# A change to a kernel

A Trainium2 kernel in raw Bass. Each change is traced through the code before it is run; then its result is given, and at the end why.

## The inputs

From the reference program:

~~~python
D_MODEL = 1024
BATCH = 1
SEQ = 512
DEPTH = 2
DEC_BATCH = 8
DEC_SEQ = 4
PAST_LEN = 4096
PAGE_SIZE = 128
N_MIXERS = 2
N_LRU = (DEPTH + 1) // 2
N_GDN = DEPTH // 2
CONV_W = 4
LRU_WIDTH = D_MODEL
LRU_BLOCKS = 4
LRU_BW = LRU_WIDTH // LRU_BLOCKS
LRU_C = 8.0
GDN_HEADS = 8
GDN_DK = 128
GDN_DV = 128
GDN_QK = GDN_HEADS * GDN_DK
GDN_VW = GDN_HEADS * GDN_DV
GDN_CONV_DIM = 2 * GDN_QK + GDN_VW
GDN_IN_DIM = GDN_CONV_DIM + GDN_VW + 2 * GDN_HEADS
GDN_CHUNK = 64
MEM_LEN = 256
XA_HEADS = 4
XA_HD = D_MODEL // XA_HEADS
D_FF = 3 * D_MODEL
N_EXPERTS = 8
TOP_K = 2
D_FF_EXPERT = D_FF // 2
DN_ALPHA = (2 * DEPTH) ** 0.25
DN_BETA = (8 * DEPTH) ** -0.25
LN_EPS = 1e-5
RMS_EPS = 1e-6
kernel_name = "hybrid_rglru_gdn_memxattn_decode_step"
~~~

The reference program's inputs, by name, type and shape:

~~~text
x_prompt: float32 [1, 512, 1024]
x_sample: float32 [8, 4, 1024]
mem_prompt: float32 [1, 256, 1024]
state_lru_h: float32 [1, 8, 1024]
state_lru_conv: float32 [1, 8, 3, 1024]
state_gdn_s: float32 [1, 8, 8, 128, 128]
state_gdn_conv: float32 [1, 8, 3, 3072]
cache_mem_k: float32 [2, 8, 256, 4, 256]
cache_mem_v: float32 [2, 8, 256, 4, 256]
ln_g: float32 [2, 3, 1024]
ln_b: float32 [2, 3, 1024]
xa_wq: float32 [2, 1024, 1024]
xa_wk: float32 [2, 1024, 1024]
xa_wv: float32 [2, 1024, 1024]
xa_wo: float32 [2, 1024, 1024]
lru_w_in: float32 [1, 1024, 2048]
lru_conv_w: float32 [1, 4, 1024]
lru_conv_b: float32 [1, 1024]
lru_gate_w: float32 [1, 4, 256, 512]
lru_gate_b: float32 [1, 4, 512]
lru_lambda: float32 [1, 1024]
lru_w_out: float32 [1, 1024, 1024]
gdn_w_in: float32 [1, 1024, 4112]
gdn_conv_w: float32 [1, 4, 3072]
gdn_a_log: float32 [1, 8]
gdn_dt_bias: float32 [1, 8]
gdn_norm_g: float32 [1, 128]
gdn_w_out: float32 [1, 1024, 1024]
ffn_w_gu: float32 [1, 1024, 6144]
ffn_w_down: float32 [1, 3072, 1024]
moe_router: float32 [1, 1024, 8]
moe_w_gu: float32 [1, 8, 1024, 3072]
moe_w_down: float32 [1, 8, 1536, 1024]
~~~

## The kernel

This version passes the check below. Parts that the changes do not touch are left out, as marked.

~~~python
import concourse.bass as bass
from concourse import mybir
from contextlib import ExitStack
P = 128
D, KT = 1024, 8
TP, NB, TS = 512, 8, 4
NS = NB * TS
T = TP + NS
HT = T // 2
CW, HIST = 4, 3
EXTP = HIST + TP
SEG = HIST + TS
EXT = EXTP + NB * SEG
CONV = EXT - HIST
NL, NLN = 2, 6
XH, XD, MEM, MT = 4, 256, 256, 2
GH, C, NC = 8, 128, 4
# ... lines 18 to 24 stand in the diff
CAPS = (208, 192, 168, 160, 144, 136, 128, 128)
CMAX = max(CAPS)
BASE = tuple(sum(CAPS[:r]) for r in range(8))
# ... lines 28 to 34 left out
RING, PAIRS = 3, NB
SLOTS = 16 + 8 + 4 * 8 + HALVES * 36 + GH * 4 + 8 + 4 * 8 + NE * 36
# ... lines 37 to 45 left out
_COLS = [("lcw", 8 * 4), ("lcb", 8), ("lgb", 16), ("lam", 8), ("h0", 64), ("lhist", 192),
         ("lng", 48), ("lnb", 48), ("gcw", 96), ("ng", 1), ("router", 64), ("wba", 128),
         ("dtb", 1), ("alog", 1), ("eps5", 1), ("eps6", 1), ("iota", 8)]
# ... lines 49 to 53 left out
_TABS = [("ident", 128), ("ones", 128), ("mincl", 128), ("levels", LEVELS * 128), ("smincl", 32), ("smask", NB)]
# ... lines 55 to 59 left out
class Serial:
    def __init__(self, eng, sem):
        self.eng, self.sem, self.base, self.k, self.total = eng, sem, 0, 0, 0
    def __call__(self, ins, sem=None, val=None):
        if sem is None:
# ... lines 65 to 71 left out
def repeat(eng, n, body, chain=None, inner=None):
    if chain is None:
        body(0)
        if n > 1:
            with eng.Fori(1, n) as i:
                body(i)
        return
    start, before = chain.base + chain.k, chain.total
    chain.base, chain.k = start, 0
    body(0)
    length = chain.total - before
    if inner is not None:
        eng.sem_inc(inner, 1)
    if n > 1:
        with eng.Fori(1, n) as i:
            chain.base, chain.k = start + i * length, 0
            body(i)
    chain.base, chain.k, chain.total = start + n * length, 0, before + n * length
def ge(eng, sem, val):
    if isinstance(val, int) and val <= 0:
        return
    eng.wait_ge(sem, val)
def trunk(nc, I, O):
    F, R = mybir.dt.float32, mybir.dt.float32r
    ALU, ACT, AX = mybir.AluOpType, mybir.ActivationFunctionType, mybir.AxisListType
    MUL, ADD, SUB = ALU.mult, ALU.add, ALU.subtract
    ds = bass.ds
    with ExitStack() as ctx:
        def sb(name, shape, dt=F):
            return ctx.enter_context(nc.sbuf_tensor(name, shape, dt))
        def sem(name):
            return ctx.enter_context(nc.semaphore(name))
# ... lines 104 to 106 left out
        xh = sb("xh", [P, KT, T], R)
        xl = sb("xl", [P, KT, T], R)
# ... lines 109 to 118 left out
        lnsq = sb("lnsq", [P, 2, T])
        lnr = sb("lnr", [P, T])
        ps = ctx.enter_context(nc.psum_tensor("ps", [P, 8, 512], F))
# ... lines 122 to 140 left out
        def pc(name, a=0, b=None):
            lo, hi = PO[name]
            return par[:, lo + a:(hi if b is None else lo + b)]
        def tc(name, a=0, b=None):
            lo, hi = TO[name]
            return tab[:, lo + a:(hi if b is None else lo + b)]
        ident, ones = tc("ident"), tc("ones")
        def pair(i):
            return ps[:, 2 * i:2 * i + 2, 0:HT]
        def two(v):
            return v.rearrange("p (h c) -> p h c", h=2)
# ... lines 152 to 154 left out
        dve_chain, act_chain = sem("dve_chain"), sem("act_chain")
# ... lines 156 to 161 left out
        lru_ext, lru_conv = sem("lru_ext"), sem("lru_conv")
        lru_gate_full, lru_gate_ev = sem("lru_gate_full"), sem("lru_gate_ev")
        lru_gelu, lru_act, lru_dve, lru_y, lru_yh = (sem("lru_gelu"), sem("lru_act"), sem("lru_dve"),
# ... lines 165 to 171 stand in the diff
        mem_in, kv_ev = sem("mem_in"), sem("kv_ev")
        q_ev, c_in, c_used = sem("q_ev"), [sem(f"c_in{i}") for i in range(RING)], sem("c_used")
        ss_pe, ss_act, ss_dve = sem("ss_pe"), sem("ss_act"), sem("ss_dve")
# ... lines 175 to 180 left out
        f_silu, f_h, f_hh, f_hl, f_y = sem("f_silu"), sem("f_h"), sem("f_hh"), sem("f_hl"), sem("f_y")
# ... lines 182 to 236 left out
        S_MOE = S_O[1] + 8
# ... lines 238 to 244 left out
        def landed(l, i):
            per = (PAIRS - i % RING + RING - 1) // RING
# ... lines 247 to 321 left out
        def _(sp):
# ... lines 323 to 364 left out
            for r in range(NE):
                e = sp.value_load(R_ki[0:1, r:r + 1], min_val=0, max_val=NE - 1)
                for q in range(36):
                    slot = S_MOE + 36 * r + q
                    j = slot % RAW
                    sp.wait_ge(w_used, slot + 1 - RAW)
# ... lines 371 to 374 left out
        def _(pool):
            nc.gpsimd.memset(flat(lnsq)[:, 0:D], 0.0).then_inc(zeroed, 1)
# ... lines 377 to 444 left out
        def _(pe):
            mm = nc.tensor.matmul
            def lin_steps(slot, direct, par_, i, ah, al, fresh=None, per=6, signals=(ln_xh, ln_xl)):
                pe.wait_ge(w_split, slot + (1 - direct))
                c = 0
                for n, (w, a) in enumerate(((wh, ah), (wl, ah), (wh, al))):
                    for k in range(KT):
                        if fresh is not None and n != 1:
                            pe.wait_ge(signals[n // 2], fresh + k + 1)
                        for h in range(2):
                            last = mm(ps[:, 2 * i + h, 0:HT], w[:, par_, k, :], a[:, k, h * HT:(h + 1) * HT],
                                      start=(n == 0 and k == 0), stop=(n == 2 and k == KT - 1))
                            c += 1
                            if c == 6 * KT:
                                last.then_inc(w_used, 1)
                            if c % per == 0:
                                yield
            def lin_tile(*args, **more):
# ... lines 463 to 488 stand in the diff
                for t in range(lo, hi):
                    if l == 0 and 8 <= t < 12 and t % 4 < 2:
                        pe.wait_ge(lru_gelu, 2 + t % 4 + 1)
                    elif l == 0 and t >= 12 and t % 4 < 2:
                        pe.wait_ge(lru_gelu, 6 + t % 4 + 1)
                    elif t >= 2:
                        pe.wait_ge(kv_ev, 16 * l + t - 1)
                    slot = kv_at(l, t)
                    pe.wait_ge(w_in[slot % RAW], 16 * (slot // RAW + 1))
                    b, q = 2 * (t % 2), slot % RAW
                    if t < 8:
                        for k in range(KT):
                            last = mm(ps[:, b, 0:MEM], raw[:, q, k, :], A_mem[:, k, :], start=(k == 0), stop=(k == KT - 1))
                    else:
                        for mt in range(MT):
                            for k in range(KT):
                                last = mm(ps[:, b, mt * P:(mt + 1) * P], A_mem[:, k, mt * P:(mt + 1) * P], raw[:, q, k, :],
                                          start=(k == 0), stop=(k == KT - 1))
                    last.then_inc(w_used, 1)
            def attention(l):
                linear(S_Q[l], (20, 32)[l], xh, xl, q_ev, 8 * l, fresh=KT * 3 * l)
                pe.wait_ge(q_ev, 8 * (l + 1))
                def scores(i):
                    pe.wait_ge(c_in[i % RING], 16 * landed(l, i))
                    for b in range(2):
                        for kk in range(2):
                            for h in range(XH):
                                last = mm(ps[h * NS:(h + 1) * NS, 2, 0:MEM], A_diag[:, 2 * h + kk, 2 * i + b, :],
# ... lines 517 to 519 left out
                def values(i):
                    pe.wait_ge(c_in[i % RING], 16 * landed(l, i))
                    for b in range(2):
                        for mt in range(MT):
                            for h in range(XH):
                                last = mm(ps[h * NS:(h + 1) * NS, 2, 0:XD], A_diag[:, mt * XH + h, 2 * (i - 4) + b, :],
                                          A_ring[i % RING][:, b, mt * D + h * XD:mt * D + (h + 1) * XD],
# ... lines 527 to 539 left out
                for h in range(XH):
# ... lines 541 to 570 left out
                    for dt in range(2):
                        for mt in range(MT):
                            last = mm(ps[:, dt, :], A_v[:, mt, (2 * h + dt) * P:(2 * h + dt + 1) * P], A_pt[:, mt, :],
# ... lines 574 to 581 left out
                pe.wait_ge(pa_ol, XH * (l + 1))
                linear(S_O[l], (20, 32)[l], xh, xl, z_ready, KT * (2 * l + 1))
            def experts(n, slot, direct, e0, first_ln):
# ... lines 585 to 595 stand in the diff
                        up(0)
                        with pe.Fori(1, FT // 2) as g:
                            up(g)
                    else:
                        with pe.Fori(0, FT // 2) as g:
                            up(g)
                    pe.wait_ge(f_hl, e12 + FT)
                    def down(g):
                        for q in range(4 * FT):
                            d, f = divmod(q, FT)
                            s, k = divmod(q, KT)
                            if k == 0:
                                pe.wait_ge(w_split, e36 + g * 6 + (24 + s + 1 - direct))
                            if f == 0:
                                ge(pe, f_y, e8 + g * 4 + (d - 3))
                            w_parts = ((wh, hh), (wh, hl), (wl, hh))
                            for m, (w, a) in enumerate(w_parts):
                                for h in range(2):
                                    last = mm(ps[:, 2 * d + h, 0:HT], w[:, s % 2, k, :], a[:, f, h * HT:(h + 1) * HT],
                                              start=(f == 0 and m == 0), stop=(f == FT - 1 and m == 2))
                            if k == KT - 1:
                                last.then_inc(w_used, 1)
                    pe.sem_inc(passed, 1)
                    if isinstance(e, int) and e + e0 == 0:
                        down(0)
                        down(1)
                    else:
                        with pe.Fori(0, 2) as g:
                            down(g)
                repeat(pe, n, one)
            def project(h, per=6, fresh=None):
                for j in range(4):
                    if j:
                        pe.wait_ge(d_ext, 3 * h + j)
                    else:
                        ge(pe, d_z, h)
                    yield from lin_steps(S_GDN + 4 * h + j, 32, j % 2, 0, xh, xl, per=per, fresh=None if j else fresh)
            def lru_rec(b):
                for j in range(2):
                    if b % 2 == 0:
                        pe.wait_ge(kv_ev, 2 * b + 7 + j)
# ... lines 637 to 669 left out
            pe.wait_ge(kv_ev, 16)
# ... lines 671 to 676 left out
            pe.wait_ge(f_y, KT * HALVES)
# ... lines 678 to 681 left out
            for k in range(KT):
                pe.wait_ge(ln_x, KT * 2 + k + 1)
# ... lines 684 to 839 left out
            def fill(n):
                for _ in range(n):
                    next(following, None)
# ... lines 843 to 855 left out
            linear(S_GOUT, 32, hh, hl, z_ready, KT * 2)
            layer_norm(3)
            attention(1)
            layer_norm(4)
            def turn_tokens(lo, hi):
                for i in range(lo, hi):
# ... lines 862 to 868 left out
            for k in range(KT):
                pe.wait_ge(ln_x, KT * 4 + k + 1)
                for tt in range(NT):
                    n = P if tt < NC else NS
                    last = mm(ps[0:n, tt, 0:NE], x[:, k, tt * P:tt * P + n], pc("router", 8 * k, 8 * k + 8),
                              start=(k == 0), stop=(k == KT - 1))
                if k == KT - 1:
                    last.then_inc(r_pe, 1)
                if k == 3:
                    turn_tokens(0, EARLY)
            pe.wait_ge(r_dve, LOADED)
            turn_tokens(EARLY, EARLY + 4)
            pe.wait_ge(r_act, TRIANGLE)
            pe.wait_ge(r_dve, CHOSEN)
            mm(ps[:, 4, 0:(NT + 1) * 8], M_tri, R_sel.rearrange("p a b -> p (a b)"), start=True, stop=False)
            mm(ps[:, 4, 0:(NT + 1) * 8], ones, R_cum.rearrange("p a b -> p (a b)"), start=False, stop=True).then_inc(r_pe, 1)
# ... lines 885 to 907 left out
            def expert(r):
                c, e12, e36 = CAPS[r], r * FT, S_MOE + r * 36
                pe.wait_ge(m_xe, KT // 2 * (r + 1))
                for q in range(24):
                    slot, g, j = e36 + q, q // 4, q % 4
                    if j % 2 == 0:
                        ge(pe, m_h, e12 + g * 2 + (j // 2 - 1))
                    pe.wait_ge(w_in[slot % RAW], 16 * (slot // RAW + 1))
                    for k in range(KT):
                        last = mm(ps[:, j // 2, (j % 2) * c:(j % 2 + 1) * c], raw[:, slot % RAW, k, :], M_x[:, r % 2, k, 0:c],
# ... lines 918 to 923 left out
                pe.wait_ge(m_h, e12 + FT)
                for q in range(KT * FT):
                    d, f = divmod(q, FT)
                    slot, k = e36 + 24 + q // KT, q % KT
                    if k == 0:
                        pe.wait_ge(w_in[slot % RAW], 16 * (slot // RAW + 1))
                    if f == 0 and d >= 2:
                        pe.wait_ge(m_yt, r * KT + (d - 1))
                    last = mm(ps[:, 2 + d % 2, 0:c], raw[:, slot % RAW, k, :], M_h[:, f, 0:c],
# ... lines 933 to 939 left out
            with pe.If(over > 0):
                pe.wait_ge(r_dve, GATES)
                for tt in range(NC):
                    nc.tensor.transpose(ps[0:NE, 5, tt * P:(tt + 1) * P], R_gp[:, tt, :], ident)
                nc.tensor.transpose(ps[0:NE, 6, 0:NS], R_gp[0:NS, NC, :], ident[0:NS, 0:NS]).then_inc(r_pe, 1)
# ... lines 945 to 951 stand in the diff
                    expert(r)
                turn(NE - 1, KT - 1)
# ... lines 954 to 966 left out
        def _(act):
# ... lines 968 to 976 left out
            def kv(l, t):
                act.wait_ge(w_used, kv_at(l, t) + 1)
                if l == 1 and t < 4:
                    s(A(A_st[:, t, :], ps[:, 2 * (t % 2), 0:MEM], ACT.Copy), kv_ev, 16 * l + t + 1)
                elif t < 8:
                    s(A(A_k[:, t, :], ps[:, 2 * (t % 2), 0:MEM], ACT.Copy), kv_ev, 16 * l + t + 1)
                else:
                    s(A(A_v[:, :, (t - 8) * P:(t - 7) * P], ps[:, 2 * (t % 2), 0:MEM].rearrange("p (a b) -> p a b", b=P),
                        ACT.Copy), kv_ev, 16 * l + t + 1)
            kv(0, 0)
            kv(0, 1)
            gate_weights(0)
            act.wait_ge(ld_x, 16)
            for k in range(KT):
                s(A(xh[:, k, :], x[:, k, :], ACT.Copy), x_split_h, k + 1)
                if k in (1, 5):
                    kv(0, 2 + k // 4)
            for t in range(4, 8):
                kv(0, t)
            act.wait_ge(zeroed, 1)
            for i in range(ZEROS):
                n = min(P, ROWS - i * P)
# ... lines 999 to 1029 stand in the diff
                act.dma_start(O["mem_k"][l], A_k).then_inc(out_done, 16)
                act.dma_start(O["mem_v"][l], A_v).then_inc(out_done, 16)
            def piece(l, i):
                act.dma_start(A_ring[i], I["cache"][l, 2 * i:2 * i + 2].rearrange("i p c -> p i c")).then_inc(c_in[i], 16)
            def attention(l):
                for t in range(8):
                    act.wait_ge(w_used, S_Q[l] + t + 1)
                    s(A(two(A_q[:, t, :]), pair(t % 2), ACT.Copy, scale=XD ** -0.5), q_ev, 8 * l + t + 1)
                def weigh(h):
                    n = XH * l + h
                    act.wait_ge(pa_max, n + 1)
                    for tt in range(4):
                        s(A(A_p[:, tt, :], ps[:, 4 + tt // 2, (tt % 2) * MEM:(tt % 2 + 1) * MEM], ACT.Exp,
                            bias=A_nm[:, tt:tt + 1], accum_out=A_rs[:, tt:tt + 1]), pa_exp, 4 * n + tt + 1)
                weigh(0)
                for h in range(XH):
# ... lines 1046 to 1050 left out
                    if h == 1:
                        act.wait_ge(ss_dve, 4 * l + S_MAX)
                        s(A(A_sp, ps[:, 2, 0:MEM], ACT.Exp, bias=A_snm, accum_out=A_srs), ss_act, 4 * l + S_EXP)
# ... lines 1054 to 1059 left out
                    s(A(xh[:, 2 * h:2 * h + 2, 0:TP], ps[:, 0:2, :], ACT.Copy), pa_oh, n + 1)
# ... lines 1061 to 1063 left out
            def experts(n, slot, e0, gated):
                def one(e):
                    e36, e12 = e * 36 + slot, (e + e0) * FT
                    def up(g):
                        for j in range(2):
                            act.wait_ge(w_used, e36 + g * 4 + (2 * j + 1))
                            ge(act, f_h, e12 + g * 2 + (j - 1))
                            s(A(two(F_s[:, j, :]), pair(2 * j), ACT.Silu), f_silu, e12 + g * 2 + (j + 1))
                            act.wait_ge(f_h, e12 + g * 2 + (j + 1))
                            s(A(hh[:, ds(g * 2 + j, 1), :], F_h[:, j:j + 1, :], ACT.Copy), f_hh, e12 + g * 2 + (j + 1))
                    repeat(act, FT // 2, up, s, passed)
# ... lines 1075 to 1101 left out
            def decays(b):
                for j in range(2):
                    act.wait_ge(lru_dve, 6 * b + j + 1)
                    s(A(L_a[:, j, :], L_r[:, j, :], ACT.Exp, scale=-1.0))
# ... lines 1106 to 1114 left out
            for b in range(BLK - 1):
# ... lines 1116 to 1123 left out
                if b == 0:
                    for t in range(8, 12):
                        kv(0, t)
# ... lines 1127 to 1129 left out
            kv(0, 12)
            root(b, 0)
            root(b, 1)
            kv(0, 13)
            high_part(b, 0)
            kv(0, 14)
            high_part(b, 1)
            kv(0, 15)
            kv_out(0)
            act.wait_ge(lru_y, 8)
# ... lines 1140 to 1157 stand in the diff
            s(A(two(B_r[1])[0:GH], pair(2)[0:GH], ACT.Sigmoid), b_act, BETA)
            act.wait_ge(b_dve, ARGUMENT)
            s(A(B_r[5][0:GH, :], B_r[5][0:GH, :], ACT.Exp, scale=-1.0))
            s(A(B_r[9][0:GH, 0:1], pc("alog")[0:GH, :], ACT.Exp), b_act, RATE)
            def ext(h, j):
                act.wait_ge(w_used, S_GDN + 4 * h + j + 1)
                ge(act, d_conv, 3 * (h - 1) + j + 1)
                s(A(G_ext[:, j, HIST:HIST + HT], ps[:, 0, 0:HT], ACT.Copy))
                s(A(G_ext[:, j, HIST + HT:HIST + TP], ps[:, 1, 0:TP - HT], ACT.Copy))
                s(A(G_ext[:, j, EXTP:EXT].rearrange("p (a b) -> p a b", b=SEG)[:, :, HIST:SEG],
                    ps[:, 1, TP - HT:HT].rearrange("p (a b) -> p a b", b=TS), ACT.Copy), d_ext, 3 * h + j + 1)
            def conv_state(h):
                ge(act, d_cso, 16 * h)
# ... lines 1171 to 1175 left out
            def gate_z(h):
                act.wait_ge(w_used, S_GDN + 4 * h + 4)
                ge(act, d_on, h - 2)
                s(A(two(G_z[h % 3]), pair(0), ACT.Silu), d_z, h + 1)
            def rows(h):
                ge(act, d_at, h)
                for r, dst in enumerate((G_gc, G_be)):
                    act.dma_start(dst, I["scratch"][r, h:h + 1, :].to_broadcast((P, T))).then_inc(d_row, 16)
            def history(h):
                ge(act, d_conv, 3 * (h - 1) + 1)
                act.dma_start(G_hist, I["gdn_hist"][h].rearrange("p (a b) -> p a b", a=3)).then_inc(d_hist, 16)
            def silu(h, j):
                act.wait_ge(d_conv, 3 * h + j + 1)
                s(A(G_qkv[h % 2][:, j, :], G_qkv[h % 2][:, j, :], ACT.Silu), d_silu, 3 * h + j + 1)
                if j < 2:
                    ge(act, d_qk, 2 * (h - 1) + j + 1)
                    s(A(G_rs[:, j, :], G_qkv[h % 2][:, j, :], ACT.Square), d_sq, 2 * h + j + 1)
            def log_length(h, j):
                act.wait_ge(d_ss, 2 * h + j + 1)
                s(A(two(G_rs[:, j, :]), pair(1), ACT.Ln, bias=pc("eps6")), d_log, 2 * h + j + 1)
# ... lines 1196 to 1253 left out
            def head(h):
# ... lines 1255 to 1277 left out
                act.preload_act_table_set("silu_and_others")
# ... lines 1279 to 1287 left out
                s(A(G_swt, ps[:, 5, 0:NS], ACT.Copy, scale=-1.0))
                s(A(G_wt, ps[:, 4, :].rearrange("p (a b) -> p a b", b=P), ACT.Copy, scale=-1.0), d_wte, h + 1)
# ... lines 1290 to 1308 left out
            out_scale(GH - 1)
            out_high(GH - 1)
            act.wait_ge(d_cso, 16 * GH)
# ... lines 1312 to 1324 stand in the diff
                w = P if tt < NC else NS
                act.wait_ge(t_tr, i + 1)
                s(A(T_x[0:w, tt, 512 * hf:512 * hf + 512], ps[0:w, TBANK[i], :], ACT.Copy), t_h, i + 1)
            act.wait_ge(r_dve, DIFFERENCE)
            s(A(R_w[:, :, 0:1], R_w[:, :, 0:1], ACT.Exp), r_act, EXPONENT)
# ... lines 1330 to 1343 left out
            def expert(r):
                c, e12, e36 = CAPS[r], r * FT, S_MOE + r * 36
                for f in range(FT):
                    act.wait_ge(w_used, e36 + 2 * f + 2)
                    ge(act, m_h, e12 + f - 1)
                    s(A(M_s[:, f % 2, 0:c], ps[:, f % 2, 0:c], ACT.Silu), m_silu, e12 + f + 1)
# ... lines 1350 to 1355 left out
            def columns(tt):
                n = P if tt < NC else NS
                for hf in range(2):
                    act.wait_ge(c_tr, 2 * tt + hf + 1)
                    for i in range(4):
                        k = 4 * hf + i
                        s(A(x[:, k, tt * P:tt * P + n], ps[:, 2 * (tt % 2) + hf, i * P:i * P + n], ACT.Identity,
                            bias=pc("lnb", 40 + k, 41 + k), scale=pc("lng", 40 + k, 41 + k)),
                          *((c_ev, 2 * tt + hf + 1) if i == 3 else ()))
                act.dma_start(O["y"][:, :, tt * P:tt * P + n], x[:, :, tt * P:tt * P + n]).then_inc(out_done, 16)
            with act.If(over > 0):
                for k in range(KT):
                    s(A(xh[:, k, :], x[:, k, :], ACT.Copy), ln_xh, KT * (NLN - 2) + k + 1)
# ... lines 1369 to 1371 left out
                def gate_row(e, first):
                    if not first:
                        act.wait_ge(f_h, (e + HALVES) * FT)
                    act.dma_start(F_g, I["scratch"][0, ds(e, 1), :].to_broadcast((P, T))).then_inc(g_in, 16)
                def one(e):
                    gate_row(e, isinstance(e, int))
                    e36, e12 = e * 36 + S_MOE, (e + HALVES) * FT
                    def up(g):
                        for j in range(2):
                            act.wait_ge(w_used, e36 + g * 4 + (2 * j + 1))
                            ge(act, f_h, e12 + g * 2 + (j - 1))
                            s(A(two(F_s[:, j, :]), pair(2 * j), ACT.Silu), f_silu, e12 + g * 2 + (j + 1))
                            act.wait_ge(f_h, e12 + g * 2 + (j + 1))
# ... lines 1385 to 1391 stand in the diff
                for r in range(NE):
                    expert(r)
                act.preload_act_table_set("natural_log_exp_and_others")
                for tt in range(NT):
                    n = P if tt < NC else NS
                    act.wait_ge(c_stat, tt + 1)
                    s(A(C_rs[0:n, tt, :], C_mv[0:n, tt, 1:2], ACT.Ln, bias=pc("eps5")[0:n, :]))
                    s(A(C_rs[0:n, tt, :], C_rs[0:n, tt, :], ACT.Exp, scale=-0.5), c_rstd, tt + 1)
# ... lines 1400 to 1404 left out
        def _(dve):
            V = nc.vector
            s = Serial(dve, dve_chain)
            def split_low(dst, src, hi, sm, val):
                s(V.tensor_tensor(dst, src, hi.bitcast(F), SUB), sm, val)
            for k in range(KT):
                dve.wait_ge(x_split_h, k + 1)
                split_low(xl[:, k, :], x[:, k, :], xh[:, k, :], x_split_l, k + 1)
# ... lines 1413 to 1432 stand in the diff
                    if n == 3:
                        s(V.tensor_tensor(x[:, t, :], xh[:, t, :].bitcast(F), xl[:, t, :].bitcast(F), ADD))
                    dve.wait_ge(w_used, slot + t + 1)
# ... lines 1436 to 1441 stand in the diff
                s(V.tensor_copy(own, A_q[:, :, TP:T].rearrange("p g (b c) -> p g b c", c=TS)), ss_dve, 4 * l + S_QUERY)
                def largest(h):
                    n = XH * l + h
# ... lines 1445 to 1448 left out
                for h in range(XH):
# ... lines 1450 to 1461 left out
                    if h == 3:
                        dve.wait_ge(ss_act, 4 * l + S_HIGH)
                        s(V.tensor_tensor(low, crossed, high.bitcast(F), SUB), ss_dve, 4 * l + S_LOW)
                    dve.wait_ge(pa_oh, n + 1)
                    s(V.tensor_tensor(xl[:, 2 * h:2 * h + 2, 0:TP], ps[:, 0:2, :], xh[:, 2 * h:2 * h + 2, 0:TP].bitcast(F), SUB),
                      pa_ol, n + 1)
            def experts(n, slot, e0, gated, n_ln):
                def one(e):
                    e36, e12, e8 = e * 36 + slot, (e + e0) * FT, (e + e0) * KT
                    if gated:
                        dve.wait_ge(g_in, e * 16 + 16)
                    def up(g):
                        for j in range(2):
                            dve.wait_ge(w_used, e36 + g * 4 + (2 * j + 2))
                            dve.wait_ge(f_silu, e12 + g * 2 + (j + 1))
                            if gated:
                                s(V.tensor_tensor(F_s[:, j, :], F_s[:, j, :], F_g, MUL))
                            s(V.tensor_tensor(two(F_h[:, j, :]), two(F_s[:, j, :]), pair(2 * j + 1), MUL), f_h, e12 + g * 2 + (j + 1))
                            dve.wait_ge(f_hh, e12 + g * 2 + (j + 1))
                            split_low(hl[:, ds(g * 2 + j, 1), :], F_h[:, j:j + 1, :], hh[:, ds(g * 2 + j, 1), :],
                                      f_hl, e12 + g * 2 + (j + 1))
                    repeat(dve, FT // 2, up, s, passed)
                    first = isinstance(e, int) and e == 0
                    for d in range(KT):
# ... lines 1486 to 1494 stand in the diff
                s(V.tensor_tensor(t0, t0, e, MUL))
                s(V.tensor_tensor(t1, t0, t0, MUL))
                s(V.tensor_scalar(t2, t1, 1.0 / 17, None, MUL))
                for m in range(7, 0, -1):
                    s(V.scalar_tensor_tensor(t2, t2, 1.0 / (2 * m + 1), t1, ADD, MUL))
                s(V.scalar_tensor_tensor(t2, t2, 1.0, t0, ADD, MUL))
                s(V.tensor_scalar(t2, t2, 2.0, None, MUL))
            sp0 = [L_sp[:, i, :] for i in range(6)]
            s(V.scalar_tensor_tensor(sp0[0], pc("lam"), -1.0, pc("lam"), MUL, ALU.max), lru_sp, 1)
            dve.wait_ge(lru_sp, 2)
            log1p_half(sp0[1], sp0[2], sp0[3], sp0[4])
            s(V.tensor_scalar(sp0[0], pc("lam"), -1.0, 0.0, MUL, ALU.max))
            s(V.tensor_tensor(sp0[0], sp0[0], sp0[4], ADD))
            s(V.tensor_scalar(sp0[0], sp0[0], LRU_C, None, MUL))
            s(V.memset(L_ext[:, :, 0:HIST], 0.0))
            lcw = pc("lcw").rearrange("p (a b) -> p a b", b=CW)
            lcb = pc("lcb").rearrange("p (a b) -> p a b", b=1)
            h0v = pc("h0").rearrange("p (a b) -> p a b", b=NB)
            lhv = pc("lhist").rearrange("p (a b) -> p a b", b=NB * HIST)
            def conv(ext, acc, out, w, bias, taps=range(CW), done=()):
                if 0 in taps and bias is None:
                    s(V.tensor_scalar(acc, ext[:, 0:CONV], w(0), None, MUL))
                elif 0 in taps:
                    s(V.tensor_scalar(acc, ext[:, 0:CONV], w(0), bias, MUL, ADD))
                for j in (1, 2):
                    if j in taps:
                        s(V.scalar_tensor_tensor(acc, ext[:, j:j + CONV], w(j), acc, MUL, ADD))
                if 3 in taps:
                    s(V.scalar_tensor_tensor(out[:, 0:TP], ext[:, 3:3 + TP], w(3), acc[:, 0:TP], MUL, ADD))
# ... lines 1524 to 1526 left out
                    s(V.scalar_tensor_tensor(o7, seg[:, 0:NB - 1, :], w(3), a7, MUL, ADD))
                    s(V.scalar_tensor_tensor(out[:, T - TS:T], ext[:, EXT - TS:EXT], w(3), acc[:, CONV - TS:CONV], MUL, ADD),
# ... lines 1529 to 1806 left out
            for m, src in ((0, R_g), (1, R_o)):
                s(V.tensor_tensor(R_tmp, R_sl, src, MUL))
                s(V.tensor_reduce(R_at[:, m, :], R_tmp, AX.X, ADD))
            s(V.tensor_copy(R_slot, R_at), r_dve, SLOTTED)
            dve.wait_ge(r_act, EXPONENT)
            s(V.tensor_scalar(R_w[:, :, 1:2], R_w[:, :, 0:1], 1.0, None, ADD))
# ... lines 1813 to 1821 left out
            def expert(r):
                c, e12 = CAPS[r], r * FT
                for f in range(FT):
                    dve.wait_ge(m_silu, e12 + f + 1)
                    s(V.tensor_tensor(M_h[:, f, 0:c], M_s[:, f % 2, 0:c], ps[:, f % 2, c:2 * c], MUL), m_h, e12 + f + 1)
# ... lines 1827 to 1831 left out
            with dve.If(over > 0):
                for k in range(KT):
                    dve.wait_ge(ln_xh, KT * (NLN - 2) + k + 1)
                    split_low(xl[:, k, :], x[:, k, :], xh[:, k, :], ln_xl, KT * (NLN - 2) + k + 1)
                for m, dst in ((0, R_g), (1, R_o)):
                    s(V.tensor_tensor(dst, dst, R_w[:, :, 1 - m:2 - m].to_broadcast((P, NT, NE)), MUL))
                s(V.tensor_tensor(R_g, R_g, R_o, ADD))
# ... lines 1839 to 1841 left out
                                      R_g[:, tt, :].unsqueeze(1).to_broadcast((P, NE, NE)), MUL))
                s(V.tensor_reduce(R_gp, R_mix.rearrange("p t (r e) -> p t r e", e=NE), AX.X, ADD), r_dve, GATES)
                dve.wait_ge(r_pe, TURNED)
# ... lines 1845 to 1851 stand in the diff
                    expert(r)
                    if r == 0:
                        dve.wait_ge(m_sent, 16 * 2 * NT)
# ... lines 1855 to 1858 left out
                def statistics(tt):
# ... lines 1860 to 1862 left out
                    for m in range(2):
                        s(V.scalar_tensor_tensor(z, Y_in[tt][m][0:n, :], R_w[0:n, tt, 1 - m:2 - m], z, MUL, ADD))
# ... lines 1865 to 1867 left out
                def normalise(tt):
                    n = P if tt < NC else NS
                    dve.wait_ge(c_rstd, tt + 1)
                    s(V.tensor_scalar(T_x[0:n, tt, :], T_x[0:n, tt, :], C_mv[0:n, tt, 0:1], C_rs[0:n, tt, :], SUB, MUL),
# ... lines 1872 to 1960 left out
    I = {k: nc.dram_tensor(k, v.shape, f32, kind="ExternalInput").ap() for k, v in ins.items()}
# ... lines 1962 to 1977 left out
~~~

## The check

Each version is built for the chip and then run in the instruction-level simulator with its race detector on. The run must end, and the outputs must be finite and agree with the reference within bounds. A version can fail by a data race, a semaphore race, a deadlock, NaN or inf, wrong values, a read of memory that it has not written, or a refusal by the build. The simulator fills memory that was never written with NaN and refuses most reads of bytes that still belong to an earlier tile.

## Change 1, to the kernel above

~~~diff
--- before.py
+++ after.py
@@ -18,7 +18,7 @@
 NT = NC + 1
 NE, FF, FT = 8, 1536, 12
 HALVES = 2
-KV1_AT = {0: (0, 2, 4), 1: (4, 7, 12), 2: (12, 14, 16)}
+KV1_AT = {0: (0, 4), 1: (4, 12), 2: (12, 16)}
 LEVELS = 7
 SLEVELS = 2
 CAP = 192
@@ -165,7 +165,7 @@
                                                      sem("lru_y"), sem("lru_yh"))
         lru_sp, lru_cst = sem("lru_sp"), sem("lru_cst")
         z_ready = sem("z_ready")
-        z_sum = sem("z_sum")
+        z_sum, z_pw, z_acc, z_sq, z_var, z_mean = sem("z_sum"), sem("z_pw"), sem("z_acc"), sem("z_sq"), sem("z_var"), sem("z_mean")
         ln_sum, ln_d, ln_sq, ln_var, ln_std, ln_n, ln_x, ln_xh, ln_xl = (
             sem("ln_sum"), sem("ln_d"), sem("ln_sq"), sem("ln_var"), sem("ln_std"), sem("ln_n"),
             sem("ln_x"), sem("ln_xh"), sem("ln_xl"))
@@ -463,26 +463,48 @@
                 for _ in lin_steps(*args, **more):
                     pass
             def linear(slot, direct, ah, al, freed, base, fresh=None):
-                for s in range(8):
+                if fresh is not None:
+                    pairs = [lin_steps(slot + s, direct, s, s, ah, al, fresh=fresh, per=2 * KT) for s in range(2)]
+                    for steps in pairs:
+                        next(steps)
+                        next(steps)
+                    for steps in pairs:
+                        for _ in steps:
+                            pass
+                for s in range(0 if fresh is None else 2, 8):
                     if s >= 2:
                         pe.wait_ge(freed, base + s - 1)
-                    lin_tile(slot + s, direct, s % 2, s % 2, ah, al, fresh=fresh if s == 0 else None)
+                    lin_tile(slot + s, direct, s % 2, s % 2, ah, al)
             def layer_norm(n):
+                if n in KV1_AT:
+                    lo, hi = KV1_AT[n]
+                    if n == 2:
+                        pe.wait_ge(f_y, KT * (HALVES - 1) + 5)
+                    else:
+                        pe.wait_ge(z_ready, KT * n + 7)
+                    kv(1, lo, lo + 1)
                 pe.wait_ge(z_sum, n + 1)
                 for h in range(2):
                     last = mm(ps[:, 4 + h, 0:HT], ones, lnsq[:, 0, h * HT:(h + 1) * HT], start=True, stop=True)
                 last.then_inc(ln_sum, 1)
+                pe.wait_ge(z_sq, n + 1)
+                for h in range(2):
+                    last = mm(ps[:, 6 + h, 0:HT], ones, lnsq[:, 1, h * HT:(h + 1) * HT], start=True, stop=True)
+                last.then_inc(ln_var, 1)
                 if n in KV1_AT:
-                    kv(1, KV1_AT[n][0], KV1_AT[n][1])
+                    kv(1, lo + 1, hi)
+                    pe.wait_ge(kv_ev, 16 + hi)
+            def last_norm(n):
+                pe.wait_ge(z_sum, n + 1)
+                for h in range(2):
+                    last = mm(ps[:, 4 + h, 0:HT], ones, lnsq[:, 0, h * HT:(h + 1) * HT], start=True, stop=True)
+                last.then_inc(ln_sum, 1)
                 for k in range(KT):
-                    pe.wait_ge(ln_sq, n * KT + k + 1)
+                    pe.wait_ge(ln_sq, k + 1)
                     for h in range(2):
                         last = mm(ps[:, 6 + h, 0:HT], ones, lnsq[:, k % 2, h * HT:(h + 1) * HT],
                                   start=(k == 0), stop=(k == KT - 1))
                     last.then_inc(ln_var, 1)
-                if n in KV1_AT:
-                    kv(1, KV1_AT[n][1], KV1_AT[n][2])
-                    pe.wait_ge(kv_ev, 16 + KV1_AT[n][2])
             def kv(l, lo, hi):
                 if lo == 0:
                     pe.wait_ge(mem_in, 16)
@@ -585,11 +607,21 @@
                 def one(e):
                     e36, e12, e8 = e * 36 + slot, (e + e0) * FT, (e + e0) * KT
                     def up(g):
-                        for j in range(4):
+                        opening = isinstance(g, int) and isinstance(e, int) and e == 0
+                        if opening:
+                            ge(pe, f_h, e12 - 1)
+                            pairs = [lin_steps(e36 + j, direct, j, j, xh, xl, fresh=KT * (first_ln - 1), per=2 * KT)
+                                     for j in range(2)]
+                            for steps in pairs:
+                                next(steps)
+                                next(steps)
+                            for steps in pairs:
+                                for _ in steps:
+                                    pass
+                        for j in range(2 if opening else 0, 4):
                             if j % 2 == 0:
                                 ge(pe, f_h, e12 + g * 2 + (j // 2 - 1))
-                            lin_tile(e36 + g * 4 + j, direct, j % 2, j, xh, xl,
-                                     fresh=KT * (first_ln - 1) if j == 0 and isinstance(g, int) and isinstance(e, int) else None)
+                            lin_tile(e36 + g * 4 + j, direct, j % 2, j, xh, xl)
                     ge(pe, f_y, e8)
                     pe.sem_inc(passed, 1)
                     if isinstance(e, int) and e == 0:
@@ -945,7 +977,7 @@
                 pe.wait_ge(r_row, 2)
                 experts(NE, S_MOE, 32, HALVES, 5)
                 pe.wait_ge(f_y, KT * (HALVES + NE))
-                layer_norm(5)
+                last_norm(5)
             with pe.Else():
                 expert_rows(0)
                 for r in range(NE):
@@ -999,31 +1031,56 @@
                 act.dma_start(rows_x[i * P:i * P + n, :], flat(lnsq)[0:n, 0:D]).then_inc(zero_st, 16)
             act.wait_ge(ld_par, 16)
             act.wait_ge(ld_tab, 16)
+            def squares(n):
+                act.preload_act_table_set("natural_log_exp_and_others")
+                for t in range(KT):
+                    if n == 2:
+                        act.wait_ge(f_y, KT * (HALVES - 1) + t + 1)
+                    else:
+                        act.wait_ge(z_ready, KT * (n - (n > 2)) + t + 1)
+                    if t >= 2:
+                        act.wait_ge(z_acc, (KT - 2) * n + t - 1)
+                    s(A(lnr[:, :] if t else lnsq[:, 1, :], x[:, t, :], ACT.Square), z_pw, KT * n + t + 1)
+            def upper(n, k):
+                act.wait_ge(ln_n, n * KT + k + 1)
+                s(A(xh[:, k, :], x[:, k, :], ACT.Identity, bias=pc("lnb", n * 8 + k, n * 8 + k + 1),
+                    scale=pc("lng", n * 8 + k, n * 8 + k + 1)), ln_xh, n * KT + k + 1)
+            def result(n, k):
+                act.wait_ge(ln_n, n * KT + k + 1)
+                s(A(x[:, k, :], x[:, k, :], ACT.Identity, bias=pc("lnb", n * 8 + k, n * 8 + k + 1),
+                    scale=pc("lng", n * 8 + k, n * 8 + k + 1)), ln_x, n * KT + k + 1)
             def layer_norm(n):
-                lo, mid, hi = KV1_AT[n] if n in KV1_AT else (0, 0, 0)
+                lo, hi = KV1_AT[n] if n in KV1_AT else (0, 0)
+                act.wait_ge(ln_sum, n + 1)
+                s(A(two(lnsq[:, 0, :]), pair(2), ACT.Square, scale=D ** -0.5), z_mean, n + 1)
+                if lo < hi:
+                    kv(1, lo)
+                act.wait_ge(z_var, n + 1)
+                s(A(lnr[:, :], lnr[:, :], ACT.Ln, bias=pc("eps5"), scale=1.0 / D))
+                s(A(lnr[:, :], lnr[:, :], ACT.Exp, scale=-0.5), ln_std, n + 1)
+                if n == 4:
+                    for k in range(KT):
+                        result(n, k)
+                    return
+                for k in range(KT):
+                    upper(n, k)
+                    if lo + 1 + k < hi:
+                        kv(1, lo + 1 + k)
+                for k in range(KT):
+                    result(n, k)
+            def last_norm(n):
                 act.preload_act_table_set("natural_log_exp_and_others")
                 for k in range(KT):
-                    act.wait_ge(ln_d, n * KT + k + 1)
+                    act.wait_ge(ln_d, k + 1)
                     if k >= 2:
-                        act.wait_ge(ln_var, n * KT + k - 1)
-                    s(A(lnsq[:, k % 2, :], x[:, k, :], ACT.Square), ln_sq, n * KT + k + 1)
-                    if k < mid - lo:
-                        kv(1, lo + k)
-                act.wait_ge(ln_var, n * KT + KT)
+                        act.wait_ge(ln_var, n + k - 1)
+                    s(A(lnsq[:, k % 2, :], x[:, k, :], ACT.Square), ln_sq, k + 1)
+                act.wait_ge(ln_var, n + KT)
                 s(A(two(lnr[:, :]), pair(3), ACT.Ln, bias=pc("eps5"), scale=1.0 / D))
                 s(A(lnr[:, :], lnr[:, :], ACT.Exp, scale=-0.5), ln_std, n + 1)
-                if n < NLN - 2:
-                    for k in range(KT):
-                        act.wait_ge(ln_n, n * KT + k + 1)
-                        s(A(xh[:, k, :], x[:, k, :], ACT.Identity, bias=pc("lnb", n * 8 + k, n * 8 + k + 1),
-                            scale=pc("lng", n * 8 + k, n * 8 + k + 1)), ln_xh, n * KT + k + 1)
                 for k in range(KT):
-                    act.wait_ge(ln_n, n * KT + k + 1)
-                    s(A(x[:, k, :], x[:, k, :], ACT.Identity, bias=pc("lnb", n * 8 + k, n * 8 + k + 1),
-                        scale=pc("lng", n * 8 + k, n * 8 + k + 1)), ln_x, n * KT + k + 1)
-                    if k < hi - mid:
-                        kv(1, mid + k)
-                    if n == NLN - 1 and k >= KT - NT:
+                    result(n, k)
+                    if k >= KT - NT:
                         k0 = 0 if k == KT - NT else k
                         act.dma_start(O["y"][:, k0:k + 1, :], x[:, k0:k + 1, :]).then_inc(out_done, 16)
             def kv_out(l):
@@ -1140,18 +1197,21 @@
             act.dma_start(O["lru_conv"], L_cst).then_inc(out_done, 16)
             act.dma_start(O["lru_h"], L_hst).then_inc(out_done, 16)
             piece(0, 0)
+            squares(0)
+            layer_norm(0)
             act.wait_ge(w_used, S_LOUT + 8)
             piece(0, 1)
             piece(0, 2)
-            layer_norm(0)
             act.dma_start(O["mem_k"][1][:, 0:4, :], A_st).then_inc(out_done, 16)
             act.wait_ge(out_done, 80)
             attention(0)
+            squares(1)
             layer_norm(1)
             act.dma_start(O["mem_k"][1][:, 4:8, :], A_k[:, 4:8, :]).then_inc(out_done, 16)
             act.dma_start(O["mem_v"][1][:, :, 0:D // 2], A_v[:, :, 0:D // 2]).then_inc(out_done, 16)
             act.wait_ge(out_done, 112)
             experts(HALVES, S_FFN, 0, False)
+            squares(2)
             layer_norm(2)
             act.dma_start(O["mem_v"][1][:, :, D // 2:D], A_v[:, :, D // 2:D]).then_inc(out_done, 16)
             act.wait_ge(b_pe, 1)
@@ -1312,13 +1372,15 @@
             act.wait_ge(d_sout, 32 * GH)
             act.dma_start(A_k, O["mem_k"][1]).then_inc(mem_in, 16)
             act.dma_start(A_v, O["mem_v"][1]).then_inc(mem_in, 16)
+            squares(3)
+            layer_norm(3)
             act.wait_ge(w_used, S_GOUT + 8)
             for i in range(RING):
                 piece(1, i)
-            layer_norm(3)
             attention(1)
             act.wait_ge(out_done, 128)
             s(A(M_tri, tc("mincl"), ACT.Exp), r_act, TRIANGLE)
+            squares(4)
             layer_norm(4)
             for i in range(2 * NT):
                 hf, tt = divmod(i, NT)
@@ -1385,7 +1447,7 @@
                             s(A(hh[:, ds(g * 2 + j, 1), :], F_h[:, j:j + 1, :], ACT.Copy), f_hh, e12 + g * 2 + (j + 1))
                     repeat(act, FT // 2, up, s, passed)
                 repeat(act, NE, one, s)
-                layer_norm(5)
+                last_norm(5)
             with act.Else():
                 s = Serial(act, act_chain2)
                 expert_rows(0)
@@ -1413,20 +1475,41 @@
             dve.wait_ge(ld_par, 16)
             dve.wait_ge(ld_tab, 16)
             def layer_norm(n):
+                def centre(k):
+                    s(V.scalar_tensor_tensor(two(x[:, k, :]), pair(2), -1.0 / D, two(x[:, k, :]), MUL, ADD))
+                dve.wait_ge(z_mean, n + 1)
+                centre(0)
+                dve.wait_ge(ln_var, n + 1)
+                s(V.tensor_tensor(two(lnr[:, :]), pair(3), two(lnsq[:, 0, :]), SUB))
+                s(V.tensor_scalar(lnr[:, :], lnr[:, :], 0.0, None, ALU.max), z_var, n + 1)
+                centre(1)
+                dve.wait_ge(ln_std, n + 1)
+                for k in range(KT):
+                    if k >= 2:
+                        centre(k)
+                    s(V.tensor_tensor(x[:, k, :], x[:, k, :], lnr[:, :], MUL), ln_n, n * KT + k + 1)
+                if n < 4:
+                    for k in range(KT):
+                        dve.wait_ge(ln_x, n * KT + k + 1)
+                        split_low(xl[:, k, :], x[:, k, :], xh[:, k, :], ln_xl, n * KT + k + 1)
+            def last_norm(n):
+                for k in range(KT):
+                    add_tile(k, n)
                 dve.wait_ge(ln_sum, n + 1)
                 for k in range(KT):
-                    s(V.scalar_tensor_tensor(two(x[:, k, :]), pair(2), -1.0 / D, two(x[:, k, :]), MUL, ADD), ln_d, n * KT + k + 1)
+                    s(V.scalar_tensor_tensor(two(x[:, k, :]), pair(2), -1.0 / D, two(x[:, k, :]), MUL, ADD), ln_d, k + 1)
                 dve.wait_ge(ln_std, n + 1)
                 for k in range(KT):
                     s(V.tensor_tensor(x[:, k, :], x[:, k, :], lnr[:, :], MUL), ln_n, n * KT + k + 1)
-                if n < NLN - 2:
-                    for k in range(KT):
-                        dve.wait_ge(ln_x, n * KT + k + 1)
-                        split_low(xl[:, k, :], x[:, k, :], xh[:, k, :], ln_xl, n * KT + k + 1)
             def add_tile(t, n):
                 if t:
                     s(V.tensor_tensor(lnsq[:, 0, :], x[:, 0, :] if t == 1 else lnsq[:, 0, :], x[:, t, :], ADD),
                       *((z_sum, n + 1) if t == KT - 1 else ()))
+            def add_square(t, n):
+                if t:
+                    dve.wait_ge(z_pw, KT * n + t + 1)
+                    add = V.tensor_tensor(lnsq[:, 1, :], lnsq[:, 1, :], lnr[:, :], ADD)
+                    s(add, *((z_acc, (KT - 2) * n + t) if t < KT - 1 else (z_sq, n + 1)))
             def residual(slot, n):
                 done = (0, 1, 1, 2, 3)[n]
                 for t in range(8):
@@ -1436,6 +1519,7 @@
                     s(V.scalar_tensor_tensor(two(x[:, t, :]), two(x[:, t, :]), ALPHA, pair(t % 2), MUL, ADD),
                       z_ready, done * KT + t + 1)
                     add_tile(t, n)
+                    add_square(t, n)
             def attention(l):
                 s(V.memset(A_own, 0.0))
                 dve.wait_ge(q_ev, 8 * (l + 1))
@@ -1486,9 +1570,14 @@
                         dve.wait_ge(w_used, e36 + (24 + ((d + 1) * FT + KT - 1) // KT))
                         s(V.scalar_tensor_tensor(two(x[:, d, :]), two(x[:, d, :]), ALPHA if first else 1.0, pair(d % 4), MUL, ADD),
                           f_y, e8 + (d + 1))
-                repeat(dve, n, one, s)
-                for k in range(KT):
-                    add_tile(k, n_ln)
+                        if isinstance(e, int) and e + 1 == n:
+                            add_tile(d, n_ln)
+                            add_square(d, n_ln)
+                if gated:
+                    repeat(dve, n, one, s)
+                else:
+                    for e in range(n):
+                        one(e)
             def log1p_half(e, t0, t1, t2):
                 s(V.tensor_scalar(t0, e, 2.0, None, ADD))
                 s(V.reciprocal(t0, t0))
@@ -1845,7 +1934,7 @@
                 s(V.tensor_copy(R_row[0:NE, 0:TP], ps[0:NE, 5, :]), r_row, 1)
                 s(V.tensor_copy(R_row[0:NE, TP:T], ps[0:NE, 6, 0:NS]), r_row, 2)
                 experts(NE, S_MOE, HALVES, True, 5)
-                layer_norm(5)
+                last_norm(5)
             with dve.Else():
                 s = Serial(dve, dve_chain2)
                 for r in range(NE):
~~~

### Trace

1. The diff, hunk by hunk.
   - `KV1_AT` becomes pairs: norms 0, 1, 2 take tiles 0-3, 4-11, 12-15.
   - Semaphores `z_pw, z_acc, z_sq, z_var, z_mean` are added.
   - PE `linear`: the first two tiles interleave when `fresh` is given. PE `layer_norm`: one early kv tile, sum into banks 4-5, squares into banks 6-7, then the remaining kv. `last_norm` keeps the old form.
   - PE `experts.up`: an opening interleave.
   - ACT: `squares`, `upper`, `result`, a new `layer_norm`, `last_norm`, and moved calls and pieces.
   - DVE: new `layer_norm`, `last_norm`, `add_square`; `experts` unrolled in Python when not gated.

2. Counts of the squares semaphores. `squares(n)` raises `z_pw` to 8n+t+1 for t=0..7. DVE `add_square(t,n)` for t≥1 waits `z_pw` ≥ 8n+t+1. It raises `z_acc` to 6n+t for t=1..6, and `z_sq` to n+1 at t=7. ACT at t≥2 waits `z_acc` ≥ 6n+t-1: t=2 needs 6n+1, the add of t=1; t=7 needs 6n+6, the add of t=6. At n=1, t=2 needs 7, raised by t=1 of n=1. `lnr` is thus single-buffered correctly.

3. Does `squares` at t=0,1 overwrite data still in use? t=0 writes `lnsq[:,1]`. At n=1, 2 and 4 its last reader is the ones matmul of the previous norm, whose completion raises `ln_var`. ACT waited `z_var`, which DVE raises after `ln_var`, so that closes. t=1 writes `lnr`, last read at these n by the DVE multiplies; ACT waited `ln_n` up to 8n in `result`. At n=0, `lnsq` was memset and its `rows_x` stores read it on ACT's queue. DVE wrote `lnsq[:,0]` in the passing code already. ACT now writes `lnsq[:,1]`, columns 544 to 1087, while the stores read flat columns 0:1024, so the stores overlap slice 1 as well as slice 0. In the old code ACT wrote slice 1 only after `ln_d`, behind DVE's residual. Whether DVE is ordered behind these stores before `residual(…,0)` is in the left-out part of `residual` or earlier. Old DVE `add_tile(1,0)` wrote slice 0 and required such an order. New ACT at t=0 waits `z_ready` ≥ 1, raised by DVE's t=0 instruction. If DVE is ordered behind the stores before the loop, that covers ACT too. The deciding line is left out.

4. Thresholds of `z_ready`. `residual` has done = (0,1,1,2,3)[n]. ACT uses n-(n>2): n=0 gives 0, 1 gives 1, 3 gives 2, 4 gives 3. These match. PE's early kv waits `z_ready` ≥ 8n+7 for n=0,1, and for n=2 `f_y` ≥ 8+5=13.
   - For n=0,1: kv(1,lo) uses bank 2*(t%2), with lo=0, 4, 12 all even, so bank 0. `residual` uses pair(t%2): pair 0 is banks 0-1, pair 1 is banks 2-3. Tile t=6 is the last on pair 0, and `z_ready` 8n+7 is its completion.
   - For n=2: the down tiles use pair(d%4), so d=4 is the last on pair 0. `f_y` = 8+5 is d=4 of the second half. Banks 2-3 (d=5) are touched by kv tile lo+1, after `z_sq`, which follows d=7.

5. kv waits on PE for t≥2: `kv_ev` ≥ 16l+t-1. For kv(1,0) there is no such wait. Banks 0 and 2 are freed by `z_ready` and `z_sum`. Tile 4 needs `kv_ev` ≥ 19, met by norm 0's trailing wait for 20. For norm 0, tile 2 needs 17: ACT's kv(1,0) follows its `z_mean` instruction, which needs only `ln_sum`. PE raises `ln_sum`, then waits `z_sq`, met by squares and adds that wait for neither `ln_sum` nor these kv tiles. No cycle.
   ACT kv order: lo after `z_mean`, then lo+1+k<hi for k=0..7. Norm 1: 4, then 5..11, which is k=0..6. Norm 2: 12, then 13..15. All are covered.
   Is the l==0 clause relevant? No, l=1. The w_in slots come through `kv_at`, and the load order in SP is unchanged. Does PE's consumption order still match the slots? Tile kv(1,lo) is first consumed after the previous linear, the same relative order as before; but old norm 0 consumed 0..3, norm 1 4..11, norm 2 12..15: the same totals. `w_used` order is unchanged.

6. Norm arithmetic. Sum S goes to banks 4-5. ACT writes Square(S·D^-0.5) = S²/D into `lnsq[:,0]` in fp32. Its reader is PE's ones matmul, which is complete at `ln_sum`. DVE computes `lnr` = ΣX² − S²/D, and clamps at 0. ACT then takes Ln(lnr/D + eps). That is the variance, correct. Cancellation is mild for residual data with a small mean.
   DVE reads `pair(2)` in `centre(0)` after `z_mean`; ACT's PSUM read of pair 2 is then done. PE writes banks 6-7 meanwhile, a different bank pair. DVE `tensor_tensor` reads pair(3) and SBUF: one PSUM input. Does `lnr` still have unread squares? `z_sq` precedes `ln_var`, so no.

7. `centre(0)` changes `x[:,0]`: did ACT's squares read it? `centre(0)` waits `z_mean`, raised by ACT after all its squares on the same chain. Closed. The `x` multiply is in place; `centre(k)` for k≥2 then the multiply are serial through `s`.

8. `ln_var` counts. PE `layer_norm` raises it by one per norm: 5 after norms 0-4. `last_norm(5)` raises 8, to 13. ACT waits `ln_var` ≥ n+k-1 = 5+k-1: k=2 needs 6, the first square consumed. Final 5+8=13. `ln_d` and `ln_sq` start at 0 and use k+1. `ln_n` stays at n*8. `ln_x` for norm 4 in `result` reaches 40; `last_norm` continues with 40+k+1. `ln_xh` at norm 4 is skipped, and the If branch raises it to 33..40 from 32. These agree.

9. In `last_norm`, DVE `add_tile(k,5)` runs after `experts`, because for the gated call `isinstance(e,int) and e+1==n` asks int e=7. `repeat` calls body(0) with an int and n=8, so it is false; the other trips are registers. Good. In the ungated call e=0,1 are ints; at e=1 tiles are added. `n_ln`=2 there. `first` is e==0 only. But `up(g)` in DVE runs through `repeat(dve, FT//2, up, s, passed)`, whose `chain.base` arithmetic works with ints. DVE increments `passed` once per e, as before.
   How do the `passed` increments compare with before? The loop form's inner increments also ran once per trip, so the total is unchanged.

10. ACT `experts` for HALVES still uses `repeat(act, n, one, s)` presumably, with its own chain. At its end ACT runs `squares(2)`: waits `f_y` ≥ 8+t+1, raised in the e=1 down. `add_square(d,2)` on DVE waits `z_pw`, ACT having no other duty. PE's down(g) waits `f_y` e8+g*4+d-3, progressing with DVE. DVE at d=1 waits for ACT t=1, which needs `f_y` 10, raised just before. No cycle. The same check for `residual`: ACT must be in `squares` while DVE adds. In the diff the order is `squares(0)` before waiting `w_used` ≥ S_LOUT+8, and `piece(0,1)` after it. `attention(0)` is then followed by `squares(1)`; ACT has finished `xh`, and PE's linear needs nothing from ACT beyond `squares(1)`. For n=3, the ring pieces come after `layer_norm(3)`; PE attention waits only later.

11. PE interleave. `lin_steps` with per=2*KT=16 yields at c=16, 32, 48; the first next reaches pass 0 (wh·ah, with `ln_xh` waits), the second pass 1 (wl·ah), for both tiles. Then pass 2 waits `ln_xl`. After the second next of the first tile, c=32; the second tile waits `w_split` slot+1. The weights live in wh/wl parity 0 and 1, so no `w_used` is needed from tile 0 before tile 1 is split. Raw ring slots suffice. PSUM pairs 0 and 1 are distinct accumulation banks, so the Trainium skill's has_written rule for groups sharing a bank is not met.
    In `linear`, pair 1 was banks 2-3: norm n's kv tiles are drained by the `kv_ev` wait. For norm 3 no kv runs; pair 1 was read by `residual` t=7, before `z_sq`. Original `linear(S_Q…)` had tile 1 without a freed wait too.
    Opening `up`: j=0 pair 0, j=1 pair 1, then j=2,3 on pairs 2,3. The norm's readers of pairs 2-3: DVE `centre(7)` reads pair 2, and its completion precedes `ln_n`, hence `ln_xh` 8, which j=0 waited. Pair 3's reader precedes `z_var`. Fine. `opening` needs int g and int e==0: up(0) is called when `isinstance(e,int) and e==0`, and the gated call's `first_ln`=5 gives fresh 32, with `ln_xh` 33..40. `ge(pe, f_h, e12-1)` at e12=24 matches the old j=0 wait.

12. Semaphore increments and waits across engines. `z_var` and `z_mean` go n+1 each, once per norm, and `z_sum` n+1. `kv` of norm 0 reading `A_st`: t<4 writes `A_st`, and its store follows `layer_norm(0)`. Tiles 4-7 write `A_k`, in norm 1, after `attention(0)`; unchanged. Each PE kv tile t≥2 waits for two back. PE kv(1,1) in bank 2 at n=0: t=1 carries no wait, and `z_sq` follows t=7's read of pair 1.
    Early kv(1,4) at norm 1 writes bank 0 while DVE reads pair 1: separate banks. Early kv(1,0) has `lo == 0: pe.wait_ge(mem_in, 16)`, met before.

13. Table set: `squares` preloads the ln/exp set; Square, Copy and Identity are fillers. Semaphores grow by five; the total is partly unseen. Norm 4: `squares(4)` comes after `attention(1)` and M_tri's wait on `out_done` 128, whose stores were issued earlier. PE reads `x` after `ln_x` 33+, into banks 0-4 `ps[0:n, tt, 0:NE]`. Bank 4 (tt=4) conflicts with a DVE read of pair 2? `centre(7)` ends after `ln_n` 40, but router k=0 starts at `ln_x` 33, raised once `ln_n` 33 stands. In the old code every `centre` came before `ln_std`, and so before any `ln_x`. Now `centre(2)` to `centre(7)` read banks 4-5 after `ln_n` 33 and 34.

14. That suspicion run by hand. DVE: multiply 0 gives `ln_n` 33, multiply 1 after; ACT's `result(4,0)` returns `ln_x` 33; PE's first router trip with tt=4, n=NS=32, writes `ps[0:32, 4, 0:8]` with start set, while `centre(2)`..`centre(7)` still read `pair(2)` = banks 4 and 5 on all 128 partitions. PE has waited only `ln_x` ≥ 33. Nothing orders DVE's later reads after it, and the bytes themselves overlap at columns 0:8. `turn_tokens(0, EARLY)` at k=3 may add more banks. The same question elsewhere: norm 2 is followed by router-like code at `ln_x` ≥ KT*2+k+1 (b/a projection) whose targets are left out. So the norm-4 router overwrites the sums: a race and, if timed so, wrong means in partitions 0-31.

15. Forecast. Counts, deadlock candidates and arithmetic all hold. The fault met is the router matmul into bank 4 against DVE's deferred `centre(k)` reads, unordered on every schedule, which the race detector should report. The riskiest other place, the zero-row stores under `squares(0)`, hangs on unseen lines.

Verdict before the run: it fails with a data race (chance of passing: 6 in 100).

### Result

The version failed with a data race.

~~~text
PsumBankConflict: PSUM bank conflict (core 0): PE WRITE(ps) and the earlier DVE READ(ps) both use PSUM bank 4, partitions 0-31, and nothing orders them: the earlier instruction is DVE instruction #1214 and engine PE is only synchronized with DVE instructions through #1212.
Prior Instruction I-24051 : DVE TensorScalarPtr wait:S[ln_n]>=34 out=[dt.float32@x_set+1088:[[4352, 128], [1, 544]]] in=[dt.float32@ps_set+2048:[[4096, 128], [512, 2], [1, 272]], -0.0009765625, dt.float32@x_set+1088:[[4352, 128], [1, 544]]] op0=AluOpType.mult reverse0=False op1=AluOpType.add reverse1=False apply_transpose=False is_tensor_scalar_addr=False is_scalar_tensor_tensor=True is_tensor_tensor_scan=False negate_second_output=False  update:S[dve_chain]++1
Current Instruction I-13166 :  PE Matmult out=[dt.float32@ps_set+2048:[[4096, 32], [1, 8]]] in=[dt.float32@par_set+513:[[717, 128], [1, 8]], dt.float32@x_set+512:[[4352, 128], [1, 32]]] start_tensor_calc=True stop_tensor_calc=False tile_size=(128, 32) tile_position=(0, 0) 
~~~

## Trying a fix

Step 14 found this: the message's PE matmul is the router's `k=0`, `tt=4` write into bank 4, and DVE #1214 is `centre(2)`, offset 1088, issued behind `ln_n` 34. Norm 2's projection waits for `ln_x`, which `upper(2,7)` already puts after every `centre`.

~~~diff
--- before.py
+++ after.py
@@ -890,4 +890,5 @@
             attention(1)
             layer_norm(4)
+            pe.wait_ge(ln_n, KT * 5)
             def turn_tokens(lo, hi):
                 for i in range(lo, hi):
~~~

`ln_n` reaches 40 only at norm 4's multiply 7, which DVE's chain puts after `centre(7)`. All reads of banks 4 and 5 therefore finish before the first router matmul and the early turns. Those multiplies need `ln_std`, already independent of this PE point, so no cycle appears. Later `ln_n` increments follow the counted ones. The remaining risk is a later fault hidden until now, in the left-out router or in `last_norm`. Chance of passing: 84 in 100.

The patched version passed the check.

The run confirms that the wait for `ln_n` 40 closes the reported race and that no fault hidden behind it fails the check; the patched version was not run on a chip. It cures the fault. The bank 4 write for `tt` 4 is already the fifth matmul of the router's first trip and needs `ln_n` 40, so the wait stands only four matmuls, the `k=0` writes into banks 0 to 3, earlier than bank 4 needs. Whether the early turns also need this order is not shown, since `TBANK` is not printed.

## Why change 1 failed

The rule that decides is that two engines must be ordered per PSUM bank and quadrant, whichever bytes they touch; it is in the message and in the PSUM page of the Trainium skill. Before the change every centring came before `ln_std`, hence before any `ln_x`, and that protected the router's first trip.

A chip is exposed to harm: a collision if the two overlap, and a router write landing first replaces sums that later centrings read. That timing was not run.

The trace in hindsight. Steps 13 and 14 decided it: the `tt=4` router write, and the centrings left behind the first `ln_x`.

Step 13 is false in "`centre(7)` ends after `ln_n` 40": it precedes the multiply that raises 40, so it ends before 40 and starts after 39. The finding does not need it, and the patched version's wait for 40 rests on the true order.

Step 14's open question on norm 2's projection is answered by printed code: for n < 4 ACT runs every `upper` before the first `result`, so it has waited for `ln_n` 24 before it raises `ln_x` 17. Every `centre` is then done, whatever banks the projection writes.

Step 3 speaks of a left-out part of `residual`; that function is printed whole and holds no wait on `zero_st`. Step 10 guessed ("presumably") at ACT's HALVES loop. The patched version keeps both places and passes, which shows no fault there but does not show which left-out line gives the order.

To carry over. When a deferred read of a PSUM pair is interleaved with the steps that signal downstream work, list the PSUM banks and quadrants that each downstream consumer on another engine accesses, and check that its first access to a shared one is ordered after the last deferred read there, or, where its writes replace nothing that those reads need, that each of its accesses and each deferred read there are ordered one way or the other.
